# A change to a kernel

A Trainium2 kernel in raw Bass. Each change is traced through the code before it is run; then its result is given, and at the end why.

## The inputs

From the reference program:

~~~python
D_MODEL = 1024
BATCH = 1
SEQ = 256
DEPTH = 2
HEAD_DIM = 64
SCALE = HEAD_DIM ** -0.5
ROPE_THETA = 10000.0
NORM_EPS = 1e-5
BAND = 128
A_HEADS = 8
A_KV_HEADS = 2
A_GROUP = A_HEADS // A_KV_HEADS
CMP_BLOCK = 32
CMP_STRIDE = 16
CMP_HIDDEN = 256
SEL_BLOCK = 64
SEL_TOPK = 16
NSA_WINDOW = 512
NSA_QBLOCK = 64
N_BRANCH = 3
B_HEADS = 8
B_KV_HEADS = 2
B_GROUP = B_HEADS // B_KV_HEADS
B_WINDOW = 128
C_HEADS = 16
C_PATTERNS = ((128, 1), (512, 4), (2048, 16))
A_Q = A_HEADS * HEAD_DIM
A_KV = A_KV_HEADS * HEAD_DIM
A_GATES = A_HEADS * N_BRANCH
B_Q = B_HEADS * HEAD_DIM
B_KV = B_KV_HEADS * HEAD_DIM
EVEN_IN = A_Q + 6 * A_KV + A_GATES + B_Q + 2 * B_KV
EVEN_MIX = A_Q + B_Q
ODD_IN = 3 * C_HEADS * HEAD_DIM
ODD_MIX = C_HEADS * HEAD_DIM
FFN_HIDDEN = -(-8 * D_MODEL // (3 * 256)) * 256
N_EVEN = (DEPTH + 1) // 2
N_ODD = DEPTH // 2
D_HEAD = 64
GRID_W = 64
Q_BLOCK = 128
RMS_EPS = 1e-6
H_A = D_MODEL // (2 * D_HEAD)
WIN_R = 8
WIN_C = 16
H_B = D_MODEL // (2 * D_HEAD)
def setup_inputs(seed=0):
    out = dict(first_inputs(seed))
    for name, value in second_inputs(seed + 1).items():
        if name != "x":
            out[name + "_2"] = value
    return out
def setup_inputs(seed=0):
    import zlib
    import numpy as np
    out = dict(_drawn_inputs(seed))
    spreads = {}
    factors = {'attn_norm': 4.511,
     'final_norm': 2.747,
     'cmp_pe_k': 8.0,
     'cmp_pe_v': 7.512,
     'sinks': 6.771,
     'gq_a_2': 6.423,
     'gk_a_2': 6.609,
     'rpb_a_2': 3.394,
     'gq_b_2': 8.0,
     'gk_b_2': 8.0,
     'g_cq_2': 8.0,
     'g_ckv_2': 5.942,
     'gq_c_2': 8.0,
     'gk_c_2': 8.0,
     'gq_d_2': 13.576,
     'lam_q1_2': 36.768,
     'lam_k1_2': 64.0,
     'lam_q2_2': 2.699,
     'lam_k2_2': 37.957,
     'gk_d_2': 4.001,
     'g_sub_d_2': 8.0}
    for name, (base, spread) in spreads.items():
        noise = np.random.default_rng([zlib.crc32(name.encode()), seed]).standard_normal(out[name].shape)
        drawn = base * np.exp(spread * noise) if base else spread * noise
        out[name] = __import__('jax').numpy.asarray(drawn.astype(out[name].dtype))
    for name, factor in factors.items():
        out[name] = (out[name] * factor).astype(out[name].dtype)
    return out
~~~

## The kernel

This version passes the check below. Parts that the changes do not touch are left out, as marked.

~~~python
import numpy as np
import concourse.bass as bass
from concourse import mybir
from contextlib import ExitStack
F32 = mybir.dt.float32
F32R = mybir.dt.float32r
BF16 = mybir.dt.bfloat16
ALU = mybir.AluOpType
ACT = mybir.ActivationFunctionType
AX = mybir.AxisListType
P = 128
T = 256
NT = T // P
D = 1024
KT = D // P
HD = 64
SCALE = HD ** -0.5
FFN = 2816
FT = FFN // P
# ... lines 20 to 39 left out
def stream():
# ... lines 41 to 45 left out
    def projection(name, which=None):
        tok, feat = COLS[name]
        for c, (_, w) in enumerate(tok + feat):
            if which is None or c in which:
                chunk(name, c, KT, w)
    def ffn(layer):
        for c in range(FT // 2):
            chunk(f"gu{layer}", c, KT, 512)
        for c in range(FT):
            chunk(f"down{layer}", c, 1, D)
# ... lines 56 to 71 left out
    chunk("w_out_o_2", 0, KT, 512, first=4)
    chunk("w_out_o_2", 1, KT, 512)
    return out
UNITS = stream()
FIRST, LAST = {}, {}
# ... lines 77 to 92 left out
BANK.update({DENSE["w_in_e"] + c: bank for c, bank in enumerate((2, 0, 2, 2, 2))})
BANK.update({DENSE["w_qkv_o"] + c: bank for c, bank in enumerate((2, 0, 2, 2, 2, 2))})
for _name in OUTS:
    BANK[DENSE[_name]], BANK[DENSE[_name] + 1] = 2, 0
BANK.update({DENSE["w_in_e_2"] + c: bank for c, bank in enumerate((0, 2, 0, 2, 2))})
for _name, _banks in [("w_in_o_2", (0, 2, 0)), ("w_cq_b_2", (2, 0)), ("w_ckv_b_2", (2, 0)), ("w_in_o_2b", (2,)),
                      ("gate_o", (2, 2)), ("gate_e", (2, 2))]:
    BANK.update({DENSE[_name] + c: bank for c, bank in enumerate(_banks)})
# ... lines 101 to 290 left out
def net(nc, a, out):
    ctx = ExitStack()
    sems = {}
    def sem(name):
        if name not in sems:
            sems[name] = ctx.enter_context(nc.semaphore(name))
        return sems[name]
    BASE = 16896
    cursor = [BASE]
    def place(name, shape, dtype=F32, at=None):
        size = 2 if dtype == BF16 else 4
        for n in shape[1:]:
            size *= n
        where = cursor[0] if at is None else at
        t = nc.alloc_sbuf_tensor_at(name, shape, dtype, offset=where)
        if at is None:
# ... lines 307 to 314 stand in the diff
    w_lo = place("w_lo", [P, RING, UNIT], F32R, at=w_at)
    table = place("table", [P, TABLE_COLS])
    gains = place("gains", [P, GAIN_COLS])
    gtab_at = cursor[0]
    gtab = place("gtab", [P, NT, 4, HD])
    w2 = place("w2", [P, 2, 192], at=gtab_at)
    gb = place("gb", [P, D])
    negm = place("negm", [P, 72, 2])
    den = place("den", [P, 72, 2])
    fac = place("fac", [P, 72, 2])
    small = place("small", [P, 736])
    pe_sb = place("pe_sb", [P, 2, 16])
    gsub = place("gsub", [P, 1])
    phase_at = cursor[0]
    z = place("z", [P, 6656])
    hA = place("hA", [P, NT, D])
    tmp = place("tmp", [P, 1536])
    extra = place("extra", [P, 3584])
    reg = place("reg", [P, 24, T])
    mixed_hi = place("mixed_hi", [P, KT, T], F32R, at=cursor[0] - 8 * 4 * T)
    mixed_lo = place("mixed_lo", [P, KT, T], F32R, at=cursor[0] - 24 * 4 * T - 4 * 3584)
    prob_at = cursor[0]
    prob = place("prob", [P, 4, 512])
    probT = place("probT", [P, 4, 512])
    assert cursor[0] <= 229368, cursor[0]
    hid_hi = place("hid_hi", [P, FT, T], F32R, at=phase_at)
# ... lines 341 to 350 stand in the diff
    rt = lambda n, w: tab(n).rearrange("p (t s d) -> p t s d", t=NT, s=2, d=w)
    rope, rope_q, rope_ax = rt("rope", HD), rt("rope_q", HD), rt("rope_ax", HD)
    rope_mla, rope_part = rt("rope_mla", 32), rt("rope_part", 16)
    cmask = tab("cmask").rearrange("p (t c) -> p t c", t=NT)
    masks = tab("masks").rearrange("p (m c) -> p m c", m=3)
    gain = lambda n: gains[:, GAIN[n][0]:GAIN[n][0] + GAIN[n][1]]
    sinks = gain("sinks")
    zw = lambda w: z[:, 0:NT * w].rearrange("p (t n) -> p t n", t=NT)
    z0, z1, z2, z3 = zw(2072), zw(3072), zw(2304), zw(1952)
    gT = z[:, 4608:6656].rearrange("p (k t) -> p k t", k=KT)
# ... lines 361 to 399 left out
    H1, KC, VC = OB + 1, 0, 64
# ... lines 401 to 405 left out
        return 0 if k == 4 else NORM_ORDER[k] * NORM_EVENTS[what]
    slot_full = [sem(f"slot_full_{s}") for s in range(RING)]
    hi_ready, lo_ready = sem("hi_ready"), sem("lo_ready")
    gates_ready = sem("gates_ready")
    units_used = sem("units_used")
    acc_free = [sem("acc_free_0"), sem("acc_free_1")]
    t_filled = sem("t_filled")
    t_drained = [sem("t_drained_even"), sem("t_drained_odd")]
    t_hi = sem("t_hi")
    scores_ready, max_ready, exp_ready = sem("scores_ready"), sem("max_ready"), sem("exp_ready")
# ... lines 416 to 421 stand in the diff
        s = w_raw[:, n % RING, 0:ks * w].rearrange("p (k n) -> p k n", k=ks)
        rows = slice(k0 * P, (k0 + ks) * P)
        if name[:2] == "gu":
            src = a["w_gate_up"][int(name[2])][rows].rearrange("(k p) n -> p k n", p=P)
            return [(s[:, :, 256 * g:256 * g + 256], src[:, :, g * FFN + c * 256:g * FFN + c * 256 + 256])
                    for g in range(2)]
        if name[:4] == "down":
            return [(s, a["w_down"][int(name[4])][c * P:c * P + P].rearrange("(k p) n -> p k n", p=P))]
        src = a[name][0][rows].rearrange("(k p) n -> p k n", p=P)
# ... lines 431 to 457 left out
        w, buf, lo = {"qp": (P, z0, 0), "qr": (P, hA, 0), "bq": (P, z0, 1304), "q": (P, z1, 0), "k": (P, z1, 1024),
                      "qa": (P, z2, 0), "ka": (P, z2, 512), "qb": (P, z2, 1536), "qd": (P, z3, 416),
                      "kd": (P, z3, 928), "qc": (MLA_D, lo_q, 0), "kc": (MLA_D, hA, 0)}[kind]
        return buf[:, t, lo + i * w:lo + (i + 1) * w]
    def pair_row(stage, kind, h):
        lo = HD * (h % 2)
        return reg[lo:lo + HD, BLOCK[stage][kind, h // 2], :]
    def dup_row(stage, kind, h, like):
        lo = HD * (like % 2)
# ... lines 467 to 474 left out
    def instances(stage):
        out = []
        if stage == "attn0":
            for q, br, odd in ((q, br, odd) for q, br in BRANCHES_0 for odd in range(2)):
                    h = 2 * q + odd
                    kk, vlo = (("ks", 896), ("kw", 1152))[br]
                    out.append(dict(q=pair_row("prep0", "qr", h), k=dup_row("prep0", kk, h // 4, h),
                                    bias=mask_rows(0), v=(z0, vlo + HD * (h // 4), HD), causal=True, half=h % 2,
                                    pair=h // 2, first=br == 0, last=False, gate=(h, br + 1)))
# ... lines 484 to 531 left out
    def mix_halves(stage):
        return (mixed_hi, mixed_lo) if stage == "attn1" else (hT_hi, hT_lo)
# ... lines 534 to 575 left out
        lo = 1024 if stage == "attn2" else 0
# ... lines 577 to 586 left out
    def _(sp):
        for t in range(NT):
            sp.dma_start(x[:, t, :], a["x"][0, t * P:(t + 1) * P, :]).then_inc(sem(f"x{t}_in"), 16)
        for n in range(len(UNITS)):
            if n >= RING:
                sp.wait_ge(units_used, n - RING + 1)
# ... lines 593 to 601 left out
    def _(pool):
# ... lines 603 to 661 left out
        for what, at in POOL_2:
# ... lines 663 to 671 left out
        for what, *at in POOL_3:
# ... lines 673 to 680 left out
            elif what == "ODG":
                pool.wait_ge(gates_ready, 1)
                pool.wait_ge(mix_hi, PAIR0["attn3"] + 4)
                g.tensor_tensor(odp, odp, gT[:, 4:8, :].rearrange("p (f h) t -> p f (h t)", f=2), ALU.mult)\
                 .then_inc(sem("od_gated"), 1)
    @block.scalar
    def _(act):
        n = nc.scalar
        split_to = [0]
        def split(upto):
            for u in range(split_to[0], min(upto, len(UNITS))):
                if UNITS[u][0] in WHOLE:
                    continue
                act.wait_ge(slot_full[u % RING], LANDED[u])
                if u >= RING:
                    act.wait_ge(units_used, u - RING + 1)
# ... lines 697 to 711 left out
        def high(k, t):
            for q in range(2):
                f = FILL[f"norm{k}", 2 * t + q]
                act.wait_ge(t_filled, f + 1)
                n.activation(norm_dst(hT_hi, 2 * t + q), ps[:, TB + f % 2, :].rearrange("p (b t) -> p b t", b=4),
# ... lines 717 to 723 left out
        def norm_down(layer, k):
            for t in range(NT):
                for c in range(2):
                    square(k, t, c, acc_free[t], DENSE[f"down{layer}"] + c + 1)
# ... lines 728 to 736 left out
        def take(name, c, dst, dense=None, done=None):
            d = DENSE[name] + c if dense is None else dense
            act.wait_ge(units_used, done)
            lo, w = dst[1:]
            n.activation(dst[0][:, 0, lo:lo + w], ps[:, BANK[d], 0:w], ACT.Copy).then_inc(acc_free[0], 1)
        def chunk(name, c, buf):
            done = LAST[name, c]
            split(done + AHEAD)
            take(name, c, (buf, *COLS[name][0][c]), done=done)
        def ffn(layer):
            split(LAST[f"gu{layer}", 0] + AHEAD)
            for t in range(NT):
                g = layer * FT + t
                if t:
                    act.wait_ge(units_used, LAST[f"gu{layer}", 0])
                else:
# ... lines 753 to 759 stand in the diff
                    act.wait_ge(t_filled, f + 1)
                    n.activation(hid_hi[:, 0:2, :].rearrange("p j t -> p (j t)"), ps[:, TB + f % 2, :], ACT.Copy)\
                     .then_inc(sem("first_hid_hi"), 1)
                g = layer * FT + j
# ... lines 764 to 775 stand in the diff
                split(LAST[f"down{layer}", j] + AHEAD)
        def mix_high(stage, e):
            p = inst_pair(stage, e)
            if stage in ("attn0", "attn1"):
                act.wait_ge(pv_done, INST0[stage] + e + 1)
                src = ps[:, OB + p % 2, 0:T]
            elif stage == "attn3" and p - PAIR0[stage] < 4:
                k = p - PAIR0[stage]
                act.wait_ge(pv_done, INST0[stage] + e + 1)
                n.activation(od[:, k, :], ps[:, OB + p % 2, 0:T], ACT.Copy)
                n.activation(od_sq_pair[:, k, :], ps[:, OB + p % 2, 0:T], ACT.Square).then_inc(mix_hi, 1)
# ... lines 787 to 804 left out
        take("w_in_e", 1, (z0, *COLS["w_in_e"][0][1]), done=LAST["w_in_e", 1])
# ... lines 806 to 844 left out
        def heads_0():
            for what, *at in ACT_0:
                if what == "hi":
                    split(unit_0(*at) + 1)
                elif what == "take":
                    take("w_in_e", at[0], (z0, *COLS["w_in_e"][0][at[0]]), done=LAST["w_in_e", at[0]])
# ... lines 851 to 861 left out
                elif what == "H1":
                    act.wait_ge(units_used, LAST["cmp_v_w1", 0])
# ... lines 864 to 877 left out
                elif what == "MH":
                    if at[0] == 0:
                        act.wait_ge(units_used, LAST["w_in_e", 4])
# ... lines 881 to 889 left out
        def heads_1():
            for what, *at in ACT_1:
                if what == "hi":
                    split(unit_1(*at) + 1)
                elif what == "take":
                    take("w_qkv_o", at[0], (z1, *COLS["w_qkv_o"][0][at[0]]), done=LAST["w_qkv_o", at[0]])
# ... lines 896 to 948 left out
        def sum_out(k):
# ... lines 950 to 952 left out
            n.activation(osum[:, k, :], ps[:, OB + p % 2, 0:T], ACT.Copy).then_inc(sem("sums_out"), 1)
        def heads_2():
            for what, *at in ACT_2:
                if what == "hi":
                    split(unit_2(*at) + 1)
                elif what == "take":
                    take("w_in_e_2", at[0], (z2, *COLS["w_in_e_2"][0][at[0]]), done=LAST["w_in_e_2", at[0]])
# ... lines 960 to 969 left out
                elif what == "gt":
                    act.wait_ge(units_used, LAST["w_in_e_2", at[0]])
# ... lines 972 to 974 left out
                elif what == "SILU":
# ... lines 976 to 978 left out
                    n.activation(every, every, ACT.Silu).then_inc(sem("gates2_ready"), 1)
# ... lines 980 to 985 left out
        def take_3(c):
            act.wait_ge(units_used, LAST[CHUNK_3[c]] if c else LAST["w_in_o_2", 0])
# ... lines 988 to 1005 left out
        def heads_3():
            for what, *at in ACT_3:
# ... lines 1008 to 1032 left out
                elif what == "gt":
                    c = at[0] - 6
                    act.wait_ge(units_used, LAST[CHUNK_3[at[0]]])
                    n.activation(gT[:, 4 * c:4 * c + 2, :].rearrange("p b t -> p (b t)"),
                                 ps[:, BANK[DENSE["gate_o"]], :], ACT.Copy).then_inc(acc_free[0], 1)
                elif what == "SILU":
# ... lines 1039 to 1041 left out
                    n.activation(every, every, ACT.Silu).then_inc(gates_ready, 1)
                elif what == "OH":
                    hf = at[0]
                    act.wait_ge(sem("od_normed"), hf + 1)
                    n.activation(hT_hi[:, 4 + 2 * hf:6 + 2 * hf, :].rearrange("p h t -> p (h t)"), odp[:, hf, :],
# ... lines 1047 to 1052 left out
    def _(dve):
# ... lines 1054 to 1060 left out
        def signal(ins, name, k=1):
            ins.then_inc(sem(name), 1)
            dve.wait_ge(sem(name), k)
        def split(upto):
            for u in range(split_to[0], min(upto, len(UNITS))):
                if UNITS[u][0] in WHOLE:
                    continue
# ... lines 1068 to 1072 left out
        def stats(k, t, eps, pieces):
            dve.wait_ge(norm_sem("ss", k), norm_at("ss", k) + pieces)
            v.scalar_tensor_tensor(out=ms[:, t:t + 1], in0=ss[:, 2 * t:2 * t + 1], scalar=eps,
                                   in1=ss[:, 2 * t + 1:2 * t + 2], op0=ALU.add, op1=ALU.add)\
             .then_inc(norm_sem("ms", k), 1)
        def scale(k, t, q, dst=None, g=None):
# ... lines 1079 to 1082 left out
            v.scalar_tensor_tensor(out=(hA if dst is None else dst)[:, t, cols], in0=x[:, t, cols],
                                   scalar=rstd[:, t:t + 1], in1=(gb if g is None else g)[:, cols],
                                   op0=ALU.mult, op1=ALU.mult).then_inc(norm_sem("h", k), 1)
        def low(k, fill):
            f = FILL[f"norm{k}", fill]
            dve.wait_ge(t_hi, NORM_HI[f"norm{k}"] + fill + 1)
            v.tensor_tensor(norm_dst(hT_lo, fill), ps[:, TB + f % 2, :].rearrange("p (b t) -> p b t", b=4),
                            norm_dst(hT_hi, fill).bitcast(F32), ALU.subtract).then_inc(t_drained[f % 2], 1)
# ... lines 1091 to 1112 left out
        def take(d, buf, lo, w, done):
            dve.wait_ge(units_used, done)
            v.tensor_copy(buf[:, 1, lo:lo + w], ps[:, BANK[d] + 1, 0:w]).then_inc(acc_free[1], 1)
        def chunk(name, c, buf):
            done = LAST[name, c]
            split(done + AHEAD)
            take(DENSE[name] + c, buf, *COLS[name][0][c], done)
            wait_taken(name, c + 1)
        def add(name, t, c):
            d = DENSE[name] + c
            cols = slice(c * 512, c * 512 + 512)
            v.tensor_tensor(x[:, t, cols], x[:, t, cols], ps[:, BANK[d] + t, :], ALU.add)\
# ... lines 1125 to 1127 left out
        def add_down(layer, t):
            name = f"down{layer}"
            if t == 0:
                dve.wait_ge(sem("down_first"), layer + 1)
            else:
                dve.wait_ge(units_used, LAST[name, FT - 1])
            add(name, t, 0)
            add(name, t, 1)
            added(name, t)
        def rotate(src, dst_list, rt_, H, half):
# ... lines 1138 to 1140 left out
            v.tensor_tensor(t_[:, :, :, 0:half], src[:, :, :, half:2 * half],
                            bc(sin[:, :, 0:half].unsqueeze(2), sh), ALU.mult)
            link(v.tensor_tensor(t_[:, :, :, half:2 * half], src[:, :, :, 0:half],
                                 bc(sin[:, :, half:2 * half].unsqueeze(2), sh), ALU.mult))
            first = dst_list[0]
            link(v.tensor_tensor(first, src, bc(cos.unsqueeze(2), [P, NT, H, 2 * half]), ALU.mult))
            for dst in reversed(dst_list):
                link(v.tensor_tensor(dst, first, t_, ALU.add))
        def ffn(layer):
            f = FILL[f"hidden{layer}", 0]
            for j in range(FT):
                g = layer * FT + j
                if j % 2 == 0:
                    split(LAST[f"gu{layer}", j // 2] + AHEAD)
                if j == 2:
                    dve.wait_ge(t_filled, f + 1)
                if j == 4:
                    dve.wait_ge(sem("first_hid_hi"), layer + 1)
# ... lines 1159 to 1169 stand in the diff
            for j in range(FT):
                split(LAST[f"down{layer}", j] + AHEAD)
        def masked(stage, j):
            i, it = INST0[stage] + j, INST[stage][j]
            dve.wait_ge(scores_ready, i + 1)
            if j >= 4:
                dve.wait_ge(t_filled, FILL[stage, j - 4] + 1)
            if stage == "attn2":
                dve.wait_ge(sem("bias_ready"), j + 1)
            for t in range(NT):
# ... lines 1180 to 1184 left out
                ins = v.tensor_tensor_reduce(out=out_, in0=in_, in1=it["bias"](t), scale=-1.0, scalar=-4.0 * NEG,
                                             op0=ALU.add, op1=ALU.min, accum_out=negm[:, i, t:t + 1])
            return ins
        def maximum(stage, j):
            i, it = INST0[stage] + j, INST[stage][j]
            dve.wait_ge(scores_ready, i + 1)
            if it["bias"] is None:
                logits = ps[:, score_bank(i), :].rearrange("p (t k) -> p t k", t=2)
                v.tensor_reduce(out=negm[:, i, :], in_=logits, axis=AX.X, op=ALU.max, negate=True)\
# ... lines 1194 to 1223 left out
        def mix_product(stage, e):
            p = inst_pair(stage, e)
            src = ps[:, OB + p % 2, 0:T]
# ... lines 1227 to 1234 left out
            v.tensor_tensor(product_of(stage, p), src, gT[:, mix_tile(stage, p), :], ALU.mult).then_inc(mix_prod, 1)
        def mix_low(stage, e):
# ... lines 1237 to 1239 left out
            src = product_of(stage, p) if gated(stage, e) else ps[:, OB + p % 2, 0:T]
# ... lines 1241 to 1262 left out
        def blocks_0(s):
# ... lines 1264 to 1266 left out
            for u in range(2):
                for l2 in range(2):
# ... lines 1269 to 1271 left out
                    ins = v.tensor_tensor(bt[pr, s, :, u * CMP:(u + 1) * CMP], src,
                                          bc(pe_sb[pr, s, :].unsqueeze(2), [64, 16, CMP]), ALU.add)
            ins.then_inc(sem("blocks"), 1)
        def gates_0():
            dve.wait_ge(sem("gains_in"), 16)
            link(v.tensor_scalar(nsink, sinks, -1.0, None, ALU.mult))
            dve.wait_ge(sem("gate_exp"), 1)
            link(v.tensor_scalar(small[:, 200:248], small[:, 200:248], 1.0, None, ALU.add))
            link(v.reciprocal(small[:, 200:248], small[:, 200:248]))
        def sigmoid_0():
# ... lines 1282 to 1284 left out
            link(v.tensor_scalar(sig, sig, 1.0, None, ALU.add))
            link(v.reciprocal(sig, sig))
            src, sg = (b.rearrange("p (f s n) -> p f s n", f=2, s=2) for b in (ps[:, TB + f % 2, 0:128], sig))
            v.tensor_tensor(h1k[:, :, :], src[:, :, 0, 0:2 * CMP], sg[:, :, 0, 0:2 * CMP], ALU.mult)
            for k in range(2):
                a_, b_ = (w_[:, k, 1, 0:2 * CMP].rearrange("p (u c) -> p u c", u=2) for w_ in (src, sg))
                ins = v.tensor_tensor(h1v[:, k, :, :, 0:CMP], bc(a_.unsqueeze(2), [P, 2, 4, CMP]),
                                      bc(b_.unsqueeze(2), [P, 2, 4, CMP]), ALU.mult)
# ... lines 1293 to 1302 left out
        def maximum_0(p, h):
# ... lines 1304 to 1308 left out
            elif h:
# ... lines 1310 to 1313 left out
                v.tensor_tensor(esink[:, k:k + 2, :], negm[:, i:i + 2, :],
                                bc(sinks[:, k:k + 2].unsqueeze(2), [P, 2, 2]), ALU.add).then_inc(sem("sink_shift"), 1)
        def factors(stage, p):
# ... lines 1317 to 1319 left out
            if "sink" in it:
                k = it["sink"]
                dve.wait_ge(sem("esink"), k // 2 + 1)
                link(v.tensor_tensor(den[:, two, :], den[:, two, :], esink[:, k:k + 2, :], ALU.add))
            link(v.reciprocal(fac[:, two, :], den[:, two, :]))
            if "gate" in it:
                k, br = it["gate"]
                link(v.tensor_tensor(fac[:, two, :], fac[:, two, :],
                                     gates[:, :, k:k + 2, br].rearrange("p t h -> p h t"), ALU.mult))
        def scaled(stage, p, h):
# ... lines 1330 to 1332 left out
            if INST[stage][2 * p + h].get("lam"):
                link(v.tensor_tensor(fac[:, k, :], fac[:, k, :], bc(lam[:, 2:3], [P, 2]), ALU.mult))
            if h and INST[stage][2 * p].get("diff"):
                dve.wait_ge(probs_ready, k)
                for t in range(NT):
                    row = slice(T * t, T * t + T)
                    ins = v.scalar_tensor_tensor(out=prob[:, k % 4, row], in0=prob[:, k % 4, row],
                                                 scalar=fac[:, k, t:t + 1], in1=prob[:, (k - 1) % 4, row],
                                                 op0=ALU.mult, op1=ALU.add)
# ... lines 1342 to 1344 left out
            v.tensor_scalar(prob[:, k % 4, 0:w], prob[:, k % 4, 0:w], fac[:, k, 0:1], None, ALU.mult)
            v.tensor_scalar(prob[:, k % 4, 256:512], prob[:, k % 4, 256:512], fac[:, k, 1:2], None, ALU.mult)\
             .then_inc(probs_ready, 1)
        ce = cexp.rearrange("p (g c) -> p g c", c=CMP)
        def compressed_scores():
            cs = cexp.rearrange("p (u t h o c) -> p u t h o c", u=2, t=2, h=2, o=2)
            for odd in range(2):
# ... lines 1352 to 1354 left out
                for u in range(2):
                    ins = v.tensor_tensor(cs[:, u, :, :, odd, :], sc[:, u, :, :, 0:CMP],
                                          bc(cmask[:, :, 0:CMP].unsqueeze(2), [P, 2, 2, CMP]), ALU.add)
# ... lines 1358 to 1360 left out
            link(v.tensor_reduce(out=cm, in_=ce, axis=AX.X, op=ALU.max))
            link(v.tensor_scalar(cm, cm, NEG / 2, None, ALU.max))
            signal(v.tensor_tensor(ce, ce, bc(cm.unsqueeze(2), [P, 16, CMP]), ALU.subtract), "cmp_shift")
        def compressed_probs():
            dve.wait_ge(sem("cmp_exp"), 1)
            link(v.tensor_reduce(out=cden, in_=ce, axis=AX.X, op=ALU.add))
            link(v.tensor_scalar(cden, cden, 1e-30, None, ALU.max))
            link(v.reciprocal(cfac, cden))
            for u in range(2):
                ins = v.tensor_tensor(cfac[:, 8 * u:8 * u + 8].rearrange("p (t h) -> p t h", t=2),
                                      cfac[:, 8 * u:8 * u + 8].rearrange("p (t h) -> p t h", t=2),
                                      gates[:, :, 4 * u:4 * u + 4, 0], ALU.mult)
            link(ins)
            signal(v.tensor_tensor(pcmp.rearrange("p u t h c -> p (u t h) c")[:, :, 0:CMP], ce,
                                   bc(cfac.unsqueeze(2), [P, 16, CMP]), ALU.mult), "pcmp")
# ... lines 1376 to 1408 left out
        def projection_out(name, index, k, eps):
            split(LAST[name, 1] + AHEAD)
            dve.wait_ge(units_used, LAST[name, 0])
            for t in range(NT):
                add(name, t, 0)
            dve.wait_ge(sem("out_first"), index)
            add(name, 0, 1)
# ... lines 1416 to 1420 left out
            dve.wait_ge(units_used, LAST[name, 1])
            add(name, 1, 1)
# ... lines 1423 to 1459 left out
        def head_scale(name, at, H, w, src, g=None):
# ... lines 1461 to 1518 left out
        def heads_2():
            for what, *at in DVE_2:
# ... lines 1521 to 1543 left out
                elif what == "gt":
                    dve.wait_ge(units_used, LAST["w_in_e_2", at[0]])
# ... lines 1546 to 1555 left out
        def lora_stats():
            for t in range(NT):
                dve.wait_ge(acc_free[t], DENSE["w_in_o_2"] + 1)
            for t in range(NT):
                for k, (lo, w) in enumerate(((0, 256), (256, 128))):
                    link(v.tensor_tensor_reduce(out=tmp[:, 0:w], in0=z3[:, t, lo:lo + w], in1=z3[:, t, lo:lo + w],
                                                scale=1.0 / w, scalar=0.0, op0=ALU.mult, op1=ALU.add,
                                                accum_out=lora_ss[:, 2 * t + k:2 * t + k + 1]))
            signal(v.tensor_scalar(lora_ss, lora_ss, EPS_2, None, ALU.add), "lora_ms")
        def lora_scale():
            dve.wait_ge(sem("lora_rstd"), 1)
            for t in range(NT):
                for k, (lo, w, gn) in enumerate(((0, 256, "g_cq_2"), (256, 128, "g_ckv_2"))):
                    ins = v.scalar_tensor_tensor(out=z3[:, t, lo:lo + w], in0=z3[:, t, lo:lo + w],
                                                 scalar=lora_rs[:, 2 * t + k:2 * t + k + 1], in1=gain(gn),
                                                 op0=ALU.mult, op1=ALU.mult)
            signal(ins, "lora_ready")
        def lambda_dots():
            for k in range(2):
                link(v.tensor_tensor_reduce(out=tmp[:, 0:HD], in0=gain(f"lam_q{k + 1}_2"), in1=gain(f"lam_k{k + 1}_2"),
                                            scale=1.0, scalar=0.0, op0=ALU.mult, op1=ALU.add,
                                            accum_out=ldot[:, k:k + 1]))
            dve.sem_inc(sem("lam_dots"), 1)
        def lambda_out():
            dve.wait_ge(sem("lam_exp"), 1)
            link(v.tensor_tensor(lam[:, 3:4], lam[:, 1:2], lam[:, 0:1], ALU.subtract))
            link(v.tensor_scalar(lam[:, 2:3], lam[:, 3:4], -LAM_INIT, None, ALU.add))
        def gains_3():
            link(v.tensor_scalar(gain("gq_c_2"), gain("gq_c_2"), float(MLA_D) ** -0.5, None, ALU.mult))
            link(v.tensor_scalar(gain("gq_d_2"), gain("gq_d_2"), SCALE, None, ALU.mult))
            link(v.tensor_scalar(gsub[:, :], gsub[:, :], 1.0 - LAM_INIT, None, ALU.mult))
# ... lines 1587 to 1600 left out
        def gain_3(name):
            src = heads_of(name)
            for t in range(NT):
                ins = v.tensor_tensor(src[:, t], src[:, t], bc(gain(f"g{name[0]}_c_2").unsqueeze(1), [P, 8, MLA_D]),
                                      ALU.mult)
# ... lines 1606 to 1617 left out
        def heads_3():
            for what, *at in DVE_3:
# ... lines 1620 to 1655 left out
                elif what == "gt":
                    c = at[0] - 6
                    dve.wait_ge(units_used, LAST[CHUNK_3[at[0]]])
                    v.tensor_copy(gT[:, 4 * c + 2:4 * c + 4, :].rearrange("p b t -> p (b t)"),
                                  ps[:, BANK[DENSE["gate_o"]] + 1, :]).then_inc(acc_free[1], 1)
                elif what == "ODMS":
                    dve.wait_ge(sem("od_sum"), 1)
                    v.tensor_scalar(od_rstd, ps[:, SUM, 0:8], 1.0 / P, EPS_2, ALU.mult, ALU.add)\
                     .then_inc(sem("od_ms"), 1)
                elif what == "DG":
                    dve.wait_ge(sem("od_rstd"), 1)
                    for k in range(8):
                        ins = v.tensor_scalar(od_sq[:, k // 4, P * (k % 4):P * (k % 4) + P], ident, od_rstd[:, k:k + 1],
                                              None, ALU.mult)
                    ins.then_inc(sem("od_diag"), 1)
                elif what == "ON":
# ... lines 1672 to 1674 left out
                    v.scalar_tensor_tensor(out=odp[:, hf, :], in0=odp[:, hf, :], scalar=gsub[:, 0:1],
                                           in1=ps[:, OF[hf], :], op0=ALU.mult, op1=ALU.mult)\
                     .then_inc(sem("od_normed"), 1)
                elif what == "OL":
                    hf = at[0]
                    dve.wait_ge(sem("od_hi"), hf + 1)
                    hi_, lo_ = (b[:, 4 + 2 * hf:6 + 2 * hf, :].rearrange("p h t -> p (h t)") for b in (hT_hi, hT_lo))
# ... lines 1682 to 1689 left out
    def _(pe):
# ... lines 1691 to 1715 left out
        def tile_ready(k, t, kk):
            if kk in (0, 4):
                drained(FILL[f"norm{k}", 2 * t + kk // 4])
        def product(o, lhs, rhs, start, stop):
            m.matmul(o, lhs[1], rhs[0], start=start, stop=False)
            m.matmul(o, lhs[0], rhs[0], start=False, stop=False)
            return m.matmul(o, lhs[0], rhs[1], start=False, stop=stop)
        def chunk(name, c, dense, lhs=(hT_hi, hT_lo), tiles=KT, ready=None):
            for n in range(LAST[name, c] - FIRST[name, c]):
                unit(name, c, dense, n, lhs, tiles, ready)
        def unit(name, c, dense, n, lhs=(hT_hi, hT_lo), tiles=KT, ready=None):
# ... lines 1727 to 1729 left out
            wh, wl = halves(u)
            for t in range(NT):
                if n == 0 and dense >= 2:
                    pe.wait_ge(acc_free[t], taken_before(dense))
                for k in range(ks):
                    kk = k0 + k
                    if ready and t == 0:
                        ready(kk)
                    l = tuple(b[:, kk, t * P:(t + 1) * P] for b in lhs)
                    ins = product(ps[:, BANK[dense] + t, 0:w], l, (wh[:, k, :], wl[:, k, :]),
                                  n == 0 and k == 0, u == LAST[name, c] - 1 and k == ks - 1)
            ins.then_inc(units_used, 1)
        def first_chunk(name, k):
            d = DENSE[name]
            for t in range(NT):
                if d >= 2:
                    pe.wait_ge(acc_free[t], taken_before(d))
                for u in range(FIRST[name, 0], LAST[name, 0]):
# ... lines 1748 to 1751 left out
                    wh, wl = halves(u)
                    for i in range(ks):
                        kk = k0 + i
                        tile_ready(k, t, kk)
                        l = tuple(b[:, kk, t * P:(t + 1) * P] for b in (hT_hi, hT_lo))
                        ins = product(ps[:, BANK[d] + t, 0:w], l, (wh[:, i, :], wl[:, i, :]), kk == 0, kk == KT - 1)
                    if t:
                        ins.then_inc(units_used, 1)
        def wide_unit(name, widths, dense, lhs, tiles, k):
            u = FIRST[name, 0] + k
            pe.wait_ge(lo_ready, SPLIT[u])
            kk = UNITS[u][2]
            wh, wl = halves(u)
            for c, (lo, w) in enumerate(widths):
                d = dense + c
                for t in range(NT):
                    if kk == 0:
                        pe.wait_ge(acc_free[t], taken_before(d))
                    l = tuple(b[:, kk, t * P:(t + 1) * P] for b in lhs)
                    ins = product(ps[:, BANK[d] + t, 0:w], l, (wh[:, 0, lo:lo + w], wl[:, 0, lo:lo + w]),
                                  kk == 0, kk == tiles - 1)
            ins.then_inc(units_used, 1)
        def gate_unit(name, c, dense, k):
# ... lines 1775 to 1780 left out
            wh, wl = halves(u)
            for b in range(4):
                o = ps[:, BANK[dense] + b // 2, T * (b % 2):T * (b % 2) + T]
                cols = slice(b * P, b * P + P)
                for i in range(ks):
                    kk = k0 + i
                    m.matmul(o, wl[:, i, cols], hT_hi[:, kk, :], start=kk == 0 and b % 2 == 0, stop=False,
                             skip_group_check=True)
                    m.matmul(o, wh[:, i, cols], hT_hi[:, kk, :], start=False, stop=False, skip_group_check=True)
                    ins = m.matmul(o, wh[:, i, cols], hT_lo[:, kk, :], start=False, stop=kk == KT - 1,
                                   skip_group_check=True)
            ins.then_inc(units_used, 1)
        def ffn(layer):
            for t in range(NT):
                g = layer * FT + t
                for u in range(FIRST[f"gu{layer}", 0], LAST[f"gu{layer}", 0]):
                    if t == 0 and u == LAST[f"gu{layer}", 0] - 1:
                        norm_tile(1 + 2 * layer, 1)
                    pe.wait_ge(lo_ready, SPLIT[u])
                    wh, wl = halves(u)
                    for i in range(2):
# ... lines 1802 to 1808 stand in the diff
                    ins.then_inc(even_up, 1)
            f = FILL[f"hidden{layer}", 0]
            for c in range(1, FT // 2):
# ... lines 1812 to 1829 stand in the diff
                        ins.then_inc(even_up, 1)
                    if j == 2:
                        pe.wait_ge(hid32_ready, layer * FT + 2)
                        open_fill(f)
                        for b in range(2):
                            for t in range(NT):
                                ins = m.transpose(ps[:, TB + f % 2, b * T + t * P:b * T + t * P + P],
                                                  hid32[:, t, b * P:(b + 1) * P], ident)
                        ins.then_inc(t_filled, 1)
            d = DENSE[f"down{layer}"]
            def down(j, t):
                u = FIRST[f"down{layer}", j]
                pe.wait_ge(lo_ready, SPLIT[u])
                if j < 2:
                    drained(f)
                else:
                    pe.wait_ge(hid_ready, layer * (FT - 2) + j - 1)
                wh, wl = halves(u)
# ... lines 1848 to 1854 stand in the diff
                                  j == 0, j == FT - 1)
                return ins
            for j in range(FT - TAIL):
                for t in range(NT):
                    ins = down(j, t)
                ins.then_inc(units_used, 1)
            for j in range(FT - TAIL, FT):
                ins = down(j, 0)
            ins.then_inc(sem("down_first"), 1)
            for j in range(FT - TAIL, FT):
                if j == FT - 1 and layer == 0:
                    norm_tile(2, 0)
                down(j, 1).then_inc(units_used, 1)
# ... lines 1868 to 1881 left out
        def weighted(stage, j0):
# ... lines 1883 to 1892 left out
            for kt in range(NT):
                for j in used:
# ... lines 1895 to 1899 left out
                    ins = m.matmul(ps[rows, OB + p % 2, cols], buf[:, kt, lo:lo + w], probT[:, i % 4, src],
                                   start=it["first"] and kt == 0, stop=it["last"] and kt == NT - 1,
                                   skip_group_check=True)
# ... lines 1903 to 1917 left out
        def heads_1():
            for what, *at in PE_1:
                if what == "unit":
                    unit("w_qkv_o", at[0], DENSE["w_qkv_o"] + at[0], at[1])
                elif what == "out":
                    for kk in range(2 * at[1], 2 * at[1] + 2):
                        pe.wait_ge(mix_lo, lows(PAIR0["attn1"] + kk))
# ... lines 1925 to 1952 left out
        def hidden_units(k):
# ... lines 1954 to 1964 left out
            ins.then_inc(units_used, 2)
# ... lines 1966 to 2008 left out
        def compressed_weighted(q):
            emptied(FILL["KV", 0])
            emptied(FILL["CT", 0])
            m.matmul(ps[:, OB + q % 2, 0:T], vbd[:, q // 2, P * (q % 2):P * (q % 2) + P], pcT[:, q // 2, :],
                     start=False, stop=True, skip_group_check=True).then_inc(sem("cmp_pv"), 1)
        def heads_0():
            for what, *at in PE_0:
                if what == "unit":
                    unit("w_in_e", at[0], DENSE["w_in_e"] + at[0], at[1])
                elif what == "out":
                    for kk in range(2 * at[1], 2 * at[1] + 2):
                        pe.wait_ge(mix_lo, lows(PAIR0["attn0"] + kk))
# ... lines 2021 to 2058 left out
        def project_out(name, stage, norm=None):
            def ready(kk):
                pe.wait_ge(mix_lo, lows(PAIR0[stage] + kk))
# ... lines 2062 to 2064 left out
            for t in range(NT):
                pe.wait_ge(acc_free[t], taken_before(d))
                for u in range(FIRST[name, 1], LAST[name, 1]):
                    pe.wait_ge(lo_ready, SPLIT[u])
                    wh, wl = halves(u)
                    for k in range(2):
                        if t and u == LAST[name, 1] - 1 and k == 1 and norm is not None:
                            norm_tile(norm, 0)
                        kk = UNITS[u][2] + k
                        l = tuple(b[:, kk, t * P:(t + 1) * P] for b in mix_halves(stage))
                        ins = product(ps[:, BANK[d] + t, :], l, (wh[:, k, :], wl[:, k, :]), kk == 0, kk == KT - 1)
                    if t:
                        ins.then_inc(units_used, 1)
# ... lines 2078 to 2088 left out
        def heads_2():
            for what, *at in PE_2:
# ... lines 2091 to 2094 left out
                elif what == "out":
                    for kk in range(2 * at[1], 2 * at[1] + 2):
                        pe.wait_ge(mix_lo, lows(PAIR0["attn2"] + kk))
# ... lines 2098 to 2199 left out
def tables():
# ... lines 2201 to 2215 left out
    parts = {
# ... lines 2217 to 2243 left out
~~~

## The check

Each version is built for the chip and then run in the instruction-level simulator with its race detector on. The run must end, and the outputs must be finite and agree with the reference within bounds. A version can fail by a data race, a semaphore race, a deadlock, NaN or inf, wrong values, a read of memory that it has not written, or a refusal by the build. The simulator fills memory that was never written with NaN and refuses most reads of bytes that still belong to an earlier tile.

## Change 1, to the kernel above

~~~diff
--- before.py
+++ after.py
@@ -307,8 +307,10 @@
             cursor[0] = where + (size + 31) // 32 * 32
         return t
     x = place("x", [P, NT, D])
+    hT_at = cursor[0]
     hT_hi = place("hT_hi", [P, KT, T], F32R)
     hT_lo = place("hT_lo", [P, KT, T], F32R)
+    hT_both = place("hT_both", [P, 2, KT, T], F32R, at=hT_at)
     w_hi = place("w_hi", [P, RING, UNIT], F32R)
     w_at = cursor[0]
     w_raw = place("w_raw", [P, RING, UNIT])
@@ -341,10 +343,12 @@
     hid_lo = place("hid_lo", [P, FT, T], F32R, at=phase_at + 4 * FT * T)
     silu_g = place("silu_g", [P, 2, T], at=phase_at + 8 * FT * T)
     hid32 = place("hid32", [P, 2, T], at=phase_at + 8 * FT * T + 2048)
+    gu_sum = place("gu_sum", [P, 2, 2, T], at=phase_at + 8 * FT * T + 4096)
     lr_hi = place("lr_hi", [P, 4, T], F32R, at=prob_at)
     lr_lo = place("lr_lo", [P, 4, T], F32R, at=prob_at + 4096)
     ps = ctx.enter_context(nc.psum_tensor("ps", [P, 8, 512], F32))
     TB, OB, SUM = 4, 6, 3
+    GU_BANKS = (2, OB, 0)
     OF = (SUM, 2)
     tab = lambda n: table[:, TAB[n][0]:TAB[n][0] + TAB[n][1]]
     ident = tab("ident")
@@ -416,6 +420,7 @@
     probs_ready, pv_done = sem("probs_ready"), sem("pv_done")
     mix_prod, mix_hi, mix_lo = sem("mix_prod"), sem("mix_hi"), sem("mix_lo")
     even_up, silu_ready, hid_ready = sem("even_up"), sem("silu_ready"), sem("hid_ready")
+    gu_summed = sem("gu_summed")
     hid32_ready, hid_hi_ready = sem("hid32_ready"), sem("hid_hi_ready")
     def unit_parts(n):
         name, c, k0, ks, w = UNITS[n]
@@ -753,7 +758,7 @@
                     act.wait_ge(even_up, layer * FT // 2 + 1)
                 if g >= 2:
                     act.wait_ge(hid32_ready, g - 1)
-                n.activation(silu_g[:, t, :], ps[:, g % 4, 0:T], ACT.Silu).then_inc(silu_ready, 1)
+                n.activation(silu_g[:, t, :], ps[:, t, 0:T], ACT.Silu).then_inc(silu_ready, 1)
             f = FILL[f"hidden{layer}", 0]
             for j in range(2, FT):
                 if j == 4:
@@ -764,12 +769,8 @@
                 done = LAST[f"gu{layer}", j // 2]
                 if j % 2 == 0:
                     split(done + AHEAD)
-                    act.wait_ge(even_up, layer * FT // 2 + j // 2 + 1)
-                else:
-                    act.wait_ge(units_used, done)
-                if g >= 2:
-                    act.wait_ge(hid32_ready, g - 1)
-                n.activation(silu_g[:, g % 2, :], ps[:, g % 4, 0:T], ACT.Silu).then_inc(silu_ready, 1)
+                act.wait_ge(gu_summed, layer * (FT - 2) + j - 1)
+                n.activation(silu_g[:, g % 2, :], gu_sum[:, g % 2, 0, :], ACT.Silu).then_inc(silu_ready, 1)
                 act.wait_ge(hid32_ready, g + 1)
                 n.activation(hid_hi[:, j, :], hid32[:, g % 2, :], ACT.Copy).then_inc(hid_hi_ready, 1)
             for j in range(FT):
@@ -1159,11 +1160,21 @@
                     v.tensor_tensor(hid_lo[:, 0:2, :].rearrange("p j t -> p (j t)"), ps[:, TB + f % 2, :],
                                     hid_hi[:, 0:2, :].rearrange("p j t -> p (j t)").bitcast(F32), ALU.subtract)\
                      .then_inc(t_drained[f % 2], 1)
+                if j < 2:
+                    dve.wait_ge(silu_ready, g + 1)
+                    v.tensor_tensor(hid32[:, j, :], silu_g[:, j, :], ps[:, j, T:2 * T], ALU.mult)\
+                     .then_inc(hid32_ready, 1)
+                    continue
+                if j % 2:
+                    dve.wait_ge(units_used, LAST[f"gu{layer}", j // 2])
+                else:
+                    dve.wait_ge(even_up, layer * FT // 2 + j // 2 + 1)
+                bank = GU_BANKS[(j - 2) % 3]
+                parts = ps[:, bank:bank + 2, :].rearrange("p g (s t) -> p g t s", s=2)
+                v.tensor_reduce(out=gu_sum[:, g % 2, :, :], in_=parts, axis=AX.X, op=ALU.add).then_inc(gu_summed, 1)
                 dve.wait_ge(silu_ready, g + 1)
-                v.tensor_tensor(hid32[:, g % 2, :], silu_g[:, g % 2, :], ps[:, g % 4, T:2 * T], ALU.mult)\
+                v.tensor_tensor(hid32[:, g % 2, :], silu_g[:, g % 2, :], gu_sum[:, g % 2, 1, :], ALU.mult)\
                  .then_inc(hid32_ready, 1)
-                if j < 2:
-                    continue
                 dve.wait_ge(hid_hi_ready, g + 1 - 2 * (layer + 1))
                 v.tensor_tensor(hid_lo[:, j, :], hid32[:, g % 2, :], hid_hi[:, j, :].bitcast(F32), ALU.subtract)\
                  .then_inc(hid_ready, 1)
@@ -1802,7 +1813,7 @@
                         kk = UNITS[u][2] + i
                         tile_ready(1 + 2 * layer, t, kk)
                         l = tuple(b[:, kk, t * P:(t + 1) * P] for b in (hT_hi, hT_lo))
-                        ins = product(ps[:, g % 4, :], l, (wh[:, i, :], wl[:, i, :]), kk == 0, kk == KT - 1)
+                        ins = product(ps[:, t, :], l, (wh[:, i, :], wl[:, i, :]), kk == 0, kk == KT - 1)
                     if t:
                         ins.then_inc(units_used, 1)
                 if t == 0:
@@ -1812,18 +1823,20 @@
                 first, last = FIRST[f"gu{layer}", c], LAST[f"gu{layer}", c]
                 pe.wait_ge(lo_ready, SPLIT[last - 1])
                 for j in (2 * c, 2 * c + 1):
-                    g = layer * FT + j
-                    if j >= 4:
-                        pe.wait_ge(hid32_ready, g - 3)
+                    if j >= 5:
+                        pe.wait_ge(gu_summed, layer * (FT - 2) + j - 4)
                     for gate in range(2):
+                        bank = GU_BANKS[(j - 2) % 3] + gate
+                        both = ps[:, bank, :].rearrange("p (s t) -> p s t", s=2)
+                        lo = 256 * gate + P * (j % 2)
                         for u in range(first, last):
                             wh, wl = halves(u)
-                            lo = 256 * gate + P * (j % 2)
                             for k in range(2):
                                 kk = UNITS[u][2] + k
-                                ins = product(ps[:, g % 4, T * gate:T * gate + T],
-                                              (wh[:, k, lo:lo + P], wl[:, k, lo:lo + P]),
-                                              (hT_hi[:, kk, :], hT_lo[:, kk, :]), kk == 0, kk == KT - 1)
+                                m.matmul(both, wh[:, k, lo:lo + P], hT_both[:, :, kk, :], start=kk == 0, stop=False,
+                                         skip_group_check=True)
+                                ins = m.matmul(ps[:, bank, 0:T], wl[:, k, lo:lo + P], hT_hi[:, kk, :], start=False,
+                                               stop=kk == KT - 1, skip_group_check=True)
                             if gate and j % 2:
                                 ins.then_inc(units_used, 1)
                     if j % 2 == 0:
@@ -1848,7 +1861,8 @@
                 for half in range(2):
                     if j == 0:
                         bank = BANK[d + half] + t
-                        pe.wait_ge(hid32_ready, max(g for g in range((layer + 1) * FT) if g % 4 == bank) + 1)
+                        last_tile = max(i for i in range(2, FT) if GU_BANKS[(i - 2) % 3] == bank - t)
+                        pe.wait_ge(gu_summed, layer * (FT - 2) + last_tile - 1)
                     cols = slice(half * 512, half * 512 + 512)
                     l = tuple(b[:, j, t * P:(t + 1) * P] for b in (hid_hi, hid_lo))
                     ins = product(ps[:, BANK[d + half] + t, :], l, (wh[:, 0, cols], wl[:, 0, cols]),
~~~

### Trace

1. Hunks in the diff's order.
 - `hT_both` [P,2,KT,T] F32R is laid at `hT_at`, over `hT_hi` and `hT_lo`.
 - `gu_sum` [P,2,2,T] F32 goes at `phase_at + 8*FT*T + 4096`; `GU_BANKS = (2, 6, 0)`.
 - New semaphore `gu_summed`.
 - ACT: the first two silu reads use `ps[:, t]` instead of `g % 4`. Later tiles wait on `gu_summed` and read `gu_sum`; waits on `even_up`, `units_used` and `hid32_ready, g - 1` go away.
 - DVE: tiles 0 and 1 keep the PSUM multiply. Later tiles reduce a bank pair into `gu_sum`, then multiply from there.
 - PE: first chunk into banks 0 and 1. Later tiles use one 512-column matmul plus one 256-column matmul per k, in a bank pair.
 - PE down: the opening wait becomes `gu_summed` for the last tile of that pair.

2. Addresses. `hT_hi` takes 8*256*4 = 8192 bytes, a multiple of 32, so `hT_lo` starts at `hT_at + 8192`. Index s=1 of `hT_both` has stride KT*T*4 = 8192. So `hT_both[:, 0]` is hi and `[:, 1]` is lo, byte for byte. The writers are ACT `high` and DVE `low`; both are ordered before the first chunk by `tile_ready`, which at kk 0 and 4 for t=0 and t=1 covers all four fills. Tile 2 comes after that on PE.

3. `gu_sum`: 8*22*256 = 45056, plus 4096 gives 49152, and its size 2*2*256*4 = 4096 ends it at 53248 past `phase_at`. The phase holds z 26624, hA to 34816, tmp to 40960, extra to 55296. Does it meet `mixed_lo`? That starts at the start of extra, 40960, and ends at 49152, exactly where `gu_sum` starts. `hid32` ends at 49152 too. Only the tail of `extra` is shared. The views on that tail that the attention stages use are defined in left-out lines; no printed line keeps data there across the FFN. No total space grows.

4. Arithmetic. Per k: `wh` times (hi | lo) goes to columns 0:256 and 256:512, then `wl` times hi adds to 0:256. Their sum is wh·hi + wl·hi + wh·lo, the same three terms as `product`. `start=kk == 0` is on the 512-column matmul, which is issued first in its bank, so it clears the bank's bits and sets all 512 columns. The Trainium skill's PSUM page says a matmul without `first_mm` then adds where the bit is set; the `wl` matmul adds correctly. Gate 0 and gate 1 lie in different banks, so neither start clears the other. Columns 256:512 never get a `stop`; the same page says `last_mm` has no observable effect, and `skip_group_check=True` is passed. Moving size is 2*256 = 512, at the limit, with output exactly one bank.

5. The reduce. `parts` is [P, g=2, t=256, s=2] with strides 512, 1, 256; axis X sums s, giving [P,2,256], the shape of `gu_sum[:, g % 2]`. One PSUM input, F32 in and out. Index 0 is gate (silu reads it), index 1 is up (the multiply reads it). Weight columns `256 * gate + P*(j%2)` match.

6. Bank reuse in the gu loop. Tiles: 2→(2,3), 3→(6,7), 4→(0,1), 5→(2,3), ..., 20→(2,3), 21→(6,7).
 - Tile 2, no wait: banks 2,3 last held out-projection chunk 0, read by DVE `add(name, t, 0)`. Norm tile 1 needs x of both tiles, and the first chunk needs norm tile 1. Closed.
 - Tile 3: banks 6,7 held attention outputs. The projection waits for `mix_lo` of every pair, and `mix_low` is the last printed reader of OB. Closed as far as printed.
 - Tile 4, also without a `gu_summed` wait: banks 0,1 are read by silu and multiply of tiles 0 and 1. PE after tile 2 does `pe.wait_ge(hid32_ready, layer * FT + 2)`, before tile 4. Those multiplies had waited for `silu_ready`. Closed.
 - Tile 5 waits for layer*20 + 1, which is tile 2's sum (tile i brings the count to i-1). Tile 21 waits 17, tile 18: (18-2)%3 = 1 = (21-2)%3. Closed.

7. First chunk in layer 1 now takes banks 0,1 where 22%4 gave 2,3. Bank 0+t last held out-projection chunk 1 for t, read by `add(name, t, 1)`. hT tile t needs x[t] complete, so PE writes bank t after that read.

8. Is the tile complete when DVE reduces? Even j: `even_up` ≥ 11*layer + j//2 + 1. The first chunk gives 1, chunk c gives c+1; matches. Odd j: `units_used` ≥ LAST, attached to the last `wl` matmul of gate 1. Matmuls complete in program order by the TensorE page, so gate 0 is covered as well.

9. Same-engine hazard: the multiply reads `gu_sum` just written by DVE. Between them stands `dve.wait_ge(silu_ready, g + 1)`, and ACT raises that only after `act.wait_ge(gu_summed, layer*(FT-2)+j-1)`. The reduce has completed. Slot reuse at j: the readers of j-2 are silu (waited by DVE) and the multiply, whose completion DVE learns through `hid_hi_ready`, as ACT had waited for `hid32_ready, g + 1`.

10. The removed ACT wait `hid32_ready, g - 1` guarded `silu_g`. For j ≥ 4, DVE saw `hid_hi_ready` of j-2 before summing j, and ACT waits for that sum. For j = 2 and 3 the earlier tiles take `continue` with no such wait: could silu(2) overwrite `silu_g[:, 0]` under multiply 0? DVE at j=2 first does `dve.wait_ge(t_filled, f + 1)`; that fill follows PE's wait for both multiplies. So sum 2, and silu 2 behind it, come after them. The same wait covers j=3 and also the reuse of `hid32`.

11. Deadlock. PE before tile 5 needs sum 2. DVE needs `t_filled`, raised after tile 2, and `even_up` for tile 2, both past on PE. Odd tile 2c+1 needs tile 2c-2 of chunk c-1, whose units are all used; even tile 2c needs 2c-3. The DVE `split` at chunk c-1 waits for at most LAST + AHEAD - RING, satisfied if AHEAD ≤ RING (both values are left out). ACT at j=4 waits for `t_filled`, already raised. Tile 21 needs sum 18. No cycle appears.

12. Down. For base 2 the last tile is 20, count 19; for base 0 it is 19, count 18. Each reduce covers both banks, so t=1 is covered. The down entries of `BANK` are left out; the old `g % 4` comparison limits banks to 0..3, and base 0 or 2 makes `max` nonempty. Banks 6,7 (tile 21) are next used by attention, after down's `hid_ready` waits through j=21, which follow every sum.

13. Weighing. No fault is found. The riskiest accesses are the bank pair 0,1 at tile 4, closed by `hid32_ready, layer * FT + 2`, and `silu_g` at j=2, closed by `t_filled, f + 1`. What remains is unseen use of the tail of `extra` and the builder's treatment of the alias `hT_both` for F32R. The forecast is that the version passes.

Verdict before the run: it passes the check (chance of passing: 82 in 100).

### Result

The version read memory that it had not written, or went out of bounds.

~~~text
RuntimeError: Attempt to read data for sbuf tensor hT_both_52 (id: 9) accessed memory that's potentially conflicting with
  - hT_hi_50 (line 305, 
~~~

## Trying a fix

The message says that a read through `hT_both_52` touched bytes that conflict with `hT_hi_50`; the rest is cut, so whether `hT_lo` is listed too is not shown. Change 1 added `hT_both = place(..., at=hT_at)`, a third tensor over the bytes of `hT_hi` and `hT_lo`. ACT and DVE write those bytes through the two halves, but the new matmul `m.matmul(both, wh[:, k, lo:lo + P], hT_both[:, :, kk, :], ...)` reads them through a tensor that no instruction ever wrote. Equal addresses do not pass ownership from one tensor to another. A repair must give writers and readers one tensor. Making both halves views of `hT_both` does that at the allocation and leaves every use unchanged. `gu_sum` is written and read under its own name, so it lacks this slip.

~~~diff
--- before.py
+++ after.py
@@ -308,8 +308,6 @@
         return t
     x = place("x", [P, NT, D])
-    hT_at = cursor[0]
-    hT_hi = place("hT_hi", [P, KT, T], F32R)
-    hT_lo = place("hT_lo", [P, KT, T], F32R)
-    hT_both = place("hT_both", [P, 2, KT, T], F32R, at=hT_at)
+    hT_both = place("hT_both", [P, 2, KT, T], F32R)
+    hT_hi, hT_lo = hT_both[:, 0, :, :], hT_both[:, 1, :, :]
     w_hi = place("w_hi", [P, RING, UNIT], F32R)
     w_at = cursor[0]
~~~

Every write through `hT_hi` or `hT_lo` now belongs to `hT_both`, so the wide read finds its own bytes. The tensor takes 16384 bytes, the sum of the two old ones, so no later address moves. The views are sliced as before, but a left-out use could need a tensor rather than a view. The first fault may also have hidden a conflict of `gu_sum` with the tail of `extra`. Both seem less likely than a pass. Chance of passing: 79 in 100.

The patched version passed the check.

The run confirms that a single allocation ends the refusal and that the left-out users of `hT_hi` and `hT_lo` accept views; the patched version was not run on a chip. The patch adds no wait and moves no address, so the program does the same work as before and only the check falls quiet. No overlap or part of the change is given up. "A tensor that no instruction ever wrote" holds for the printed lines; about left-out writers it is a guess.

## Why change 1 failed

The deciding rule is the one the check states: most reads of bytes that still belong to an earlier tile are refused, and this matmul's read is one of them. Ownership follows the tensor through which the bytes were written, whatever their address. Before the change, `product` read `hT_hi` and `hT_lo` under the names that ACT `high` and DVE `low` write, which kept these lines safe.

By the printed code a chip would read the intended values: the address is the same, and `tile_ready` orders the fills before the matmuls. Only the checker objects.

The trace in hindsight. Step 2 is where the fault was passed over. Its sentence "`hT_both[:, 0]` is hi and `[:, 1]` is lo, byte for byte" is true of the addresses, but the step stopped at address and order and did not ask through which tensor the bytes are written. The printed lines show three separate `place` calls, and no printed writer uses the name `hT_both`. Step 13 is wrong: "No fault is found" and the forecast do not hold, and it ranked the bank pair and `silu_g` as the riskiest accesses while it left the alias, the deciding point, as a leftover doubt.

Step 8, which decides whether a tile is complete, holds: "chunk c gives c+1" is the count within a layer, and 11 per layer matches `layer * FT // 2`.

The ordering reasons in steps 6 to 12 concern lines that the repair leaves alone, and the patched version passed the simulator with those lines in place.

To carry over. When a change adds a tensor at the address of live tensors so that one operand spans them, check under which name the bytes are written before the first read. Matching addresses do not satisfy this simulator; views of one allocation do.
